# A change to a kernel

A Trainium2 kernel in raw Bass. Each change is traced through the code before it is run; then its result is given, and at the end why.

## The inputs

From the reference program:

~~~python
D_MODEL = 2048
BATCH = 1
SEQ = 256
DEPTH = 1
CHUNK = 64
Q_BLOCK = 128
MEM_LEN = 256
EPS = 1e-6
CONV_WIDTH = 1024
SHORT_CONV_K = 3
DIFF_HEADS = 8
DIFF_QK_DIM = 64
DIFF_V_DIM = 2 * DIFF_QK_DIM
DIFF_QK_WIDTH = DIFF_HEADS * 2 * DIFF_QK_DIM
DIFF_WIDTH = DIFF_HEADS * DIFF_V_DIM
CROSS_HEADS = 4
CROSS_HEAD_DIM = 256
CROSS_WIDTH = CROSS_HEADS * CROSS_HEAD_DIM
N_BRANCH = 3
D_FF = 5632
FFN_CONV_K = 3
IN_SPLITS = (CONV_WIDTH, CONV_WIDTH, CONV_WIDTH, DIFF_QK_WIDTH, DIFF_QK_WIDTH, DIFF_WIDTH, CROSS_WIDTH)
IN_WIDTH = sum(IN_SPLITS)
IN_OFFSETS = tuple(int(o) for o in np.cumsum(IN_SPLITS)[:-1])
kernel_name = "hybrid_gated_conv_diffattn_memxattn_block"
_drawn_inputs = setup_inputs
def setup_inputs(seed: int = 0) -> dict:
    key = jax.random.key(seed)
    ks = jax.random.split(key, 26)
    def nrm(k, shape, scale):
        return jax.random.normal(k, shape, jnp.float32) * scale
    def gain(k, shape):
        return 1.0 + 0.05 * jax.random.normal(k, shape, jnp.float32)
    L, D = DEPTH, D_MODEL
    return {
        "x": nrm(ks[0], (BATCH, SEQ, D), 1.0),
        "mem": nrm(ks[1], (BATCH, MEM_LEN, D), 1.0),
        "g_mix_pre": gain(ks[2], (L, D)),
        "w_in": nrm(ks[3], (L, D, IN_WIDTH), D ** -0.5),
        "w_gate": nrm(ks[4], (L, D, N_BRANCH * D), D ** -0.5),
        "b_gate": nrm(ks[5], (L, N_BRANCH * D), 0.02),
        "conv_w": nrm(ks[6], (L, SHORT_CONV_K, CONV_WIDTH), SHORT_CONV_K ** -0.5),
        "w_conv_out": nrm(ks[7], (L, CONV_WIDTH, D), CONV_WIDTH ** -0.5),
        "lambda_q1": nrm(ks[8], (L, DIFF_QK_DIM), 0.1),
        "lambda_k1": nrm(ks[9], (L, DIFF_QK_DIM), 0.1),
        "lambda_q2": nrm(ks[10], (L, DIFF_QK_DIM), 0.1),
        "lambda_k2": nrm(ks[11], (L, DIFF_QK_DIM), 0.1),
        "g_diff_sub": gain(ks[12], (L, DIFF_V_DIM)),
        "w_diff_out": nrm(ks[13], (L, DIFF_WIDTH, D), DIFF_WIDTH ** -0.5),
        "g_mem": gain(ks[14], (L, D)),
        "w_mem_kv": nrm(ks[15], (L, D, 2 * CROSS_WIDTH), D ** -0.5),
        "w_cross_out": nrm(ks[16], (L, CROSS_WIDTH, D), CROSS_WIDTH ** -0.5),
        "w_o": nrm(ks[17], (L, D, D), D ** -0.5),
        "g_mix_post": gain(ks[18], (L, D)),
        "g_ffn_pre": gain(ks[19], (L, D)),
        "w_up": nrm(ks[20], (L, D, 2 * D_FF), D ** -0.5),
        "ffn_conv_w": nrm(ks[21], (L, FFN_CONV_K, 2 * D_FF), FFN_CONV_K ** -0.5),
        "w_down": nrm(ks[22], (L, D_FF, D), D_FF ** -0.5),
        "g_ffn_post": gain(ks[23], (L, D)),
    }
def setup_inputs(seed=0):
    import zlib
    import numpy as np
    out = dict(_drawn_inputs(seed))
    spreads = {}
    factors = {'b_gate': 8.0, 'lambda_k1': 8.0, 'lambda_q2': 8.0, 'g_mem': 8.0}
    for name, (base, spread) in spreads.items():
        noise = np.random.default_rng([zlib.crc32(name.encode()), seed]).standard_normal(out[name].shape)
        drawn = base * np.exp(spread * noise) if base else spread * noise
        out[name] = __import__('jax').numpy.asarray(drawn.astype(out[name].dtype))
    for name, factor in factors.items():
        out[name] = (out[name] * factor).astype(out[name].dtype)
    return out
~~~

## The kernel

This version passes the check below. Parts that the changes do not touch are left out, as marked.

~~~python
from contextlib import ExitStack
import concourse.bass as bass
from concourse import mybir
F32 = mybir.dt.float32
F32R = mybir.dt.float32r
ALU = mybir.AluOpType
ACT = mybir.ActivationFunctionType
AX = mybir.AxisListType
P = 128
NT = 2
TOK = NT * P
CW = 512
BPC = CW // P
KB = 2
RING = 4
EPS = 1e-6
LAMBDA_INIT = 0.8 - 0.6 * 1.0
AHEAD = 1
MID = [(0, 0), (0, 1), (0, 2), (0, 3), (1, 0), (1, 1), (1, 2), (1, 3)]
SQ = 32
WARM = 6
def build_block_kernel(nc, x, mem, g_mix_pre, w_in, w_gate, b_gate, conv_w, w_conv_out,
                       lambda_q1, lambda_k1, lambda_q2, lambda_k2, g_diff_sub, w_diff_out,
                       g_mem, w_mem_kv, w_cross_out, w_o, g_mix_post,
                       g_ffn_pre, w_up, ffn_conv_w, w_down, g_ffn_post, out):
    D = x.shape[2]
    CONV = conv_w.shape[2]
    FF = w_down.shape[1]
    CROSS = w_cross_out.shape[1]
    DIFF = w_diff_out.shape[1]
    DH, DQK = 8, 64
    CH, CHD = 4, CROSS // 4
    DK = D // P
    HK = CONV // P
    FK = FF // P
    NCH = D // CW
    NUP = FF // CW
    GATE_OF = (0, 2, 1)
    assert x.shape[1] == TOK and mem.shape[1] == TOK and DIFF == DH * P and CONV == DIFF == CROSS
    in_cols = {"cb": 0, "cc": CONV, "cv": 2 * CONV, "dq": 3 * CONV, "dk": 4 * CONV, "dv": 5 * CONV, "xq": 6 * CONV}
    proj = [("mv", 0), ("mv", 1), ("mk", 0), ("mk", 1), ("xq", 0), ("xq", 1),
            ("cc", 0), ("cv", 0), ("cc", 1), ("cv", 1), ("cb", 0), ("cb", 1),
            ("dq", 0), ("dq", 1), ("dk", 0), ("dk", 1), ("dv", 0), ("dv", 1)]
    NP = len(proj)
    turned = [p for p in proj if p[0] in ("mk", "xq", "cv", "cb", "dq", "dk")]
    TI = {p: k for k, p in enumerate(turned)}
    X_COPY = [8, 13, 18, 23]
    X_LOAD = [8, 11, 14, 17]
    CROSS_STEP = 7
    T_MERGE = len(turned)
    CONVS = [p for p in turned if p[0] in ("cv", "cb")]
    R_MERGE = len(CONVS)
    MOVED = 16 * (P // SQ) ** 2
    CB = DK // KB
    OB = HK // KB
    DB = FK // KB
    DBV = -(-DB // RING) * RING
    SB = CB + OB
    N_BR = NP * CB
    N_O = N_BR + 3 * NCH * SB
    N_UP = N_O + NCH * CB
    N_DN = N_UP + 2 * NUP * CB
    E_BR = NP // 2
    E_O = E_BR + 3 * NCH
    E_UP = E_O + NCH // 2
    E_DN = E_UP + NUP
    with ExitStack() as ctx:
        def sem(name):
            return ctx.enter_context(nc.semaphore(name))
        K = 1024
        base = -(-nc.sbuf_base // 32) * 32
        CONST, CONST_SIZE = 48 * K, 3 * K + 512
        RA = CONST + CONST_SIZE
        RB = RA + 32 * K
        RD = RB + 32 * K
        RC = RD + 76 * K
        ctx.enter_context(nc.sbuf_tensor("arena", [P, (RC + 16 * K) // 4], F32))
# ... lines 78 to 83 stand in the diff
        def const(name, shape):
            n = 4
            for d in shape[1:]:
                n *= d
            o = cpos[0]
            cpos[0] += -(-n // 32) * 32
            assert cpos[0] <= CONST + CONST_SIZE
            return at(name, o, shape)
        ident = const("ident", [P, P])
        NV = 2 * DK + 3 * HK + 1
        gmem_v = const("gmem_v", [P, DK])
        vecs = const("vecs", [P, NV])
        up_taps = const("up_taps", [P, 3, 2 * FK])
        g_sub = const("g_sub", [P, 1])
        minus_half = const("minus_half", [P, NT])
        lam_dots = const("lam_dots", [P, 2])
        lam_exp = const("lam_exp", [P, 2])
        minus_lam = const("minus_lam", [P, 1])
        sq_mem = const("sq_mem", [P, NT])
        sq_x = const("sq_x", [P, NT])
        mean_sq = const("mean_sq", [P, NT])
        r_mem = const("r_mem", [P, NT])
        r_x = const("r_x", [P, NT])
        r_mix = const("r_mix", [P, NT])
        r_h2 = const("r_h2", [P, NT])
        r_out = const("r_out", [P, NT])
        sq_part = const("sq_part", [P, NT, NCH])
        sq_mix = const("sq_mix", [P, NT])
        sq_h2 = const("sq_h2", [P, NT])
        sq_part2 = const("sq_part2", [P, NT, NCH])
        sq_down = const("sq_down", [P, NT])
        top = const("top", [P, NT, 2])
        neg_top = const("neg_top", [P, NT, 2])
        psum_e = const("psum_e", [P, NT, 2])
        inv_e = const("inv_e", [P, NT, 2])
        lam_inv = const("lam_inv", [P, NT])
        sq_o = const("sq_o", [P, NT])
        ms_o = const("ms_o", [P, NT])
        r_o = const("r_o", [P, NT])
        table_warm = const("table_warm", [P, NT])
        g_pre_v, g_ffn_v = vecs[:, 0:DK], vecs[:, DK:2 * DK]
        taps_v = vecs[:, 2 * DK:2 * DK + 3 * HK]
        hT_hi = at("hT_hi", RA, [P, DK, TOK], F32R)
        hT_lo = at("hT_lo", RA + 16 * K, [P, DK, TOK], F32R)
        h2_hi, h2_lo = hT_hi, hT_lo
        y_down = at("y_down", RA, [P, NT, D])
        g_last = at("g_last", RA + 16 * K, [P, D])
        memT_hi = at("memT_hi", RB, [P, DK, TOK], F32R)
        memT_lo = at("memT_lo", RB + 16 * K, [P, DK, TOK], F32R)
        qT = at("qT", RB, [P, HK, TOK])
        kT = at("kT", RB + 8 * K, [P, HK, TOK])
        v_tok = at("v_tok", RB + 16 * K, [P, NT, DIFF])
        xqT = at("xqT", RB + 24 * K, [P, HK, TOK])
        mixT_hi = at("mixT_hi", RB, [P, DK, TOK], F32R)
        mixT_lo = at("mixT_lo", RB + 16 * K, [P, DK, TOK], F32R)
        mem_sb = at("mem_sb", RC, [P, NT, D])
        y_conv_hi = at("y_conv_hi", RC, [P, HK, TOK], F32R)
        y_conv_lo = at("y_conv_lo", RC + 8 * K, [P, HK, TOK], F32R)
        x_res = at("x_res", RC, [P, NT, D])
        x_sb = at("x_sb", RD, [P, NT, D])
# ... lines 144 to 188 left out
        kept_hi = [at(f"kept_hi{s}", RD + 16 * K + 4 * K * s, [P, KB, CW], F32R) for s in range(RING)] + w_hi
        kept_lo = [at(f"kept_lo{s}", RD + 44 * K + 4 * K * s, [P, KB, CW], F32R) for s in range(RING)] + w_lo
# ... lines 191 to 202 left out
        MID_T = [PS[:, 4 + p % 4, :].rearrange("p (b t) -> p b t", t=P) for p in range(len(MID))]
        TURN = PS[:, 4:6, :].rearrange("p b (c t) -> p (b c) t", t=TOK)
        SCORE = PS[:, 6:8, :]
        SCORE_T = PS[:, 6:8, :].rearrange("p b (c t) -> p (b c) t", t=TOK)
        mem_in = [sem(f"mem_in{g}") for g in range(NCH)]
        mem_first = sem("mem_first")
        x_in = [sem(f"x_in{g}") for g in range(NCH)]
        gmem_in, vec_in, lam_in, up_rows_in = (sem(n) for n in ("gmem_in", "vec_in", "lam_in", "up_rows_in"))
        bias_in, xres_in, gpost_in, glast_in = (sem(n) for n in ("bias_in", "xres_in", "gpost_in", "glast_in"))
        raw_in = [sem(f"raw_in{s}") for s in range(RING)]
        stream_pace = sem("stream_pace")
        norm_pace, act_pace = sem("norm_pace"), sem("act_pace")
        hi_ready = sem("hi_ready")
        lo_ready = sem("lo_ready")
        block_done = sem("block_done")
        evacuated = [sem("evacuated0"), sem("evacuated1")]
        ident_ready, zero_ready, const_turned, const_ready = (sem(n) for n in ("ident_ready", "zero_ready", "const_turned", "const_ready"))
        first_turned = sem("first_turned")
        first_hi = sem("first_hi")
        prep_turned, prep_hi, prep_lo = (sem(n) for n in ("prep_turned", "prep_hi", "prep_lo"))
        squares = sem("squares")
        rms_ready = sem("rms_ready")
        rms_mean = sem("rms_mean")
        lam_mul, lam_dot, lam_e, lam_ready = (sem(n) for n in ("lam_mul", "lam_dot", "lam_e", "lam_ready"))
        turned_done = sem("turned_done")
        turned_read = sem("turned_read")
        proj_in = sem("proj_in")
        merge_in = sem("merge_in")
        x_copied = sem("x_copied")
        x_moved_in = [sem("x_moved_in0"), sem("x_moved_in1")]
        tap0, tap1 = sem("tap0"), sem("tap1")
        yconv_hi, yconv_lo = sem("yconv_hi"), sem("yconv_lo")
        x_scores, x_top, x_exp, x_norm, x_inv = (sem(n) for n in ("x_scores", "x_top", "x_exp", "x_norm", "x_inv"))
        x_pT, x_pT_in, x_oT, x_hi, x_lo, x_max = (sem(n) for n in ("x_pT", "x_pT_in", "x_oT", "x_hi", "x_lo", "x_max"))
        d_qk, d_scores, d_mask, d_max, d_top, d_exp = (sem(n) for n in ("d_qk", "d_scores", "d_mask", "d_max", "d_top", "d_exp"))
        d_inv, d_scaled, d_a, d_a_in, d_aT, d_o = (sem(n) for n in ("d_inv", "d_scaled", "d_a", "d_a_in", "d_aT", "d_o"))
        d_o_in = sem("d_o_in")
        d_sq, d_ms, d_r, d_on, d_oT, d_hi, d_lo = (sem(n) for n in ("d_sq", "d_ms", "d_r", "d_on", "d_oT", "d_hi", "d_lo"))
        gate_ready, gated_sum, mix_hi = (sem(n) for n in ("gate_ready", "gated_sum", "mix_hi"))
        first_tile, mix_last = sem("first_tile"), sem("mix_last")
        mid_turned, mid_hi, mid_lo = (sem(n) for n in ("mid_turned", "mid_hi", "mid_lo"))
        up_out, up_turned, up_conv = (sem(n) for n in ("up_out", "up_squares", "up_conv"))
        up_in = [sem("up_in_gate"), sem("up_in_value")]
        mix_sq, mix_sum, x_new, h2_sq = (sem(n) for n in ("mix_sq", "mix_sum", "x_new", "h2_sq"))
        silu_done, prod_done, act_hi_done, act_lo_done = (sem(n) for n in ("silu_done", "prod_done", "act_hi_done", "act_lo_done"))
        down_first = sem("down_first")
        down_sq, down_y, down_sum, out_ready, out_stored = (sem(n) for n in ("down_sq", "down_y", "down_sum", "out_ready", "out_stored"))
        block = ctx.enter_context(nc.Block())
        def cols(w, k0, c0):
            return w[0, k0 * P:(k0 + KB) * P, bass.ds(c0, CW)].rearrange("(c p) n -> p c n", p=P)
        mix_order = ([(0, i) for i in range(CB - KB)] + [(1, i) for i in range(CB - KB)]
                     + [(c, i) for c in range(2) for i in range(CB - KB, CB)])
        def mix_block(c, i):
            return mix_order[CB * c + i] if c < 2 else (c, i)
        def gate_slot(j):
            return gate_conv[:, bass.ds(BPC * j, BPC), :]
        def value_slot(j):
            return value_conv[:, bass.ds(BPC * j, BPC), :]
        def gate_block(j, b):
            return gate_conv[:, bass.ds(BPC * j + b, 1), :].rearrange("p a t -> p (a t)")
# ... lines 263 to 270 stand in the diff
                if not isinstance(n, int) or n + i >= RING:
                    sp.wait_ge(lo_ready, n + i - RING + 1)
                    if not isinstance(n, int):
                        sp.sem_inc(stream_pace, 1)
                sp.dma_start(raw[i % RING][:], cols(w, k0, c0)).then_inc(raw_in[i % RING], 16)
            def mem_columns(c0, c1, landed):
                sp.dma_start(mem_sb[:, :, c0:c1], mem[0, :, c0:c1].rearrange("(t p) n -> p t n", p=P)).then_inc(landed, 16)
            def constants():
                for dst, src in ((vec_rows[0:DK, :], g_mix_pre[0].rearrange("(b p) -> b p", p=P)),
                                 (vec_rows[DK:2 * DK, :], g_ffn_pre[0].rearrange("(b p) -> b p", p=P)),
                                 (vec_rows[2 * DK:2 * DK + 3 * HK, :], conv_w[0].rearrange("k (b p) -> (k b) p", p=P)),
                                 (vec_rows[2 * DK + 3 * HK:NV, :], g_diff_sub)):
                    sp.dma_start(dst, src).then_inc(vec_in, 16)
                sp.dma_start(up_rows[0:2 * FK, :, :], ffn_conv_w[0].rearrange("k (b p) -> b k p", p=P)).then_inc(up_rows_in, 16)
                for n, l in enumerate((lambda_q1, lambda_k1, lambda_q2, lambda_k2)):
                    sp.dma_start(lam_rows[:, n, :], l[0].partition_broadcast(P)).then_inc(lam_in, 16)
            def move_cross(h, a):
                if a == 2:
                    sp.wait_ge(x_norm, h + 1)
                    if h:
                        sp.wait_ge(x_pT, h)
                for m in range(P // SQ):
                    sp.dma_start(p_moved[SQ * m:SQ * (m + 1), a, :, :].rearrange("p q n -> p (q n)"),
                                 p_stage[SQ * a:SQ * (a + 1), m, :, :].rearrange("p q n -> p (q n)")).then_inc(x_pT_in, 16)
            def move_squares_proj(c, a):
                k = TI[proj[c]]
                if a == 0:
                    sp.wait_ge(evacuated[c % 2], c // 2 + 1)
                    if k:
                        sp.wait_ge(turned_done, k)
                    else:
                        sp.wait_ge(x_copied, NCH)
                        sp.wait_ge(squares, 4)
                for m in range(P // SQ):
                    sp.dma_start(proj_moved[SQ * m:SQ * (m + 1), a, :, :].rearrange("p q n -> p (q n)"),
                                 proj_stage[SQ * a:SQ * (a + 1), m, :, :, :].rearrange("p b t n -> p (b t n)")).then_inc(proj_in, 16)
            def move_diff(q, a):
                if a == 2:
                    sp.wait_ge(d_a, q + 1)
                    if not isinstance(q, int):
                        sp.sem_inc(stream_pace, 1)
                    if not (isinstance(q, int) and q == 0):
                        sp.wait_ge(d_aT, q)
                        if not isinstance(q, int):
                            sp.sem_inc(stream_pace, 1)
                for m in range(P // SQ):
                    sp.dma_start(a_moved[SQ * m:SQ * (m + 1), a, :, :].rearrange("p q n -> p (q n)"),
                                 a_stage[SQ * a:SQ * (a + 1), m, :, :].rearrange("p q n -> p (q n)")).then_inc(d_a_in, 16)
            def move_heads(half, a):
                if a == 0:
                    sp.wait_ge(d_on, NCH * (half + 1))
                for m in range(P // SQ):
                    sp.dma_start(o_moved[SQ * m:SQ * (m + 1), a, :, :].rearrange("p q n -> p (q n)"),
                                 o_stage[SQ * a:SQ * (a + 1), m, :, :, :].rearrange("p h t n -> p (h t n)")).then_inc(d_o_in, 16)
            for c, (name, half) in enumerate(proj):
                for i in range(CB):
                    if c == 0 and i == 0:
                        mem_columns(0, KB * P, mem_first)
                    if name == "mk":
                        load(c * CB, i, w_mem_kv, i * KB, half * CW)
                    elif name == "mv":
                        load(c * CB, i, w_mem_kv, i * KB, CROSS + half * CW)
                    else:
                        load(c * CB, i, w_in, i * KB, in_cols[name] + half * CW)
# ... lines 335 to 348 left out
            def moves(r, j, q, i):
                if isinstance(j, int):
# ... lines 351 to 354 left out
            def move_merged(j, a):
                if a == 0:
                    sp.wait_ge(gated_sum, NCH + j + 1)
                    if not isinstance(j, int):
                        sp.sem_inc(stream_pace, 1)
                    sp.wait_ge(turned_done, T_MERGE + j)
                    if not isinstance(j, int):
                        sp.sem_inc(stream_pace, 1)
                for m in range(P // SQ):
                    sp.dma_start(merge_moved[SQ * m:SQ * (m + 1), a, :, :].rearrange("p q n -> p (q n)"),
                                 merge_stage[SQ * a:SQ * (a + 1), m, :, :, :].rearrange("p b t n -> p (b t n)")).then_inc(merge_in, 16)
            def branch_step(r, j):
                q = NCH * r + j
                n = N_BR + SB * q
                for i in range(CB):
                    load(n, i, w_gate, i * KB, GATE_OF[r] * D + j * CW)
                    moves(r, j, q, i)
                    if r == 1 and isinstance(j, int) and j == 0 and i in (5, 7):
                        t = (5, 7).index(i)
                        sp.wait_ge(block_done, N_BR + SB * NCH)
                        sp.dma_start(x_res[:, t, :], x[0, t * P:(t + 1) * P, :]).then_inc(xres_in, 16)
                    if i == 4:
                        sp.wait_ge(evacuated[0], E_BR + q)
                        if not isinstance(q, int):
                            sp.sem_inc(stream_pace, 1)
                        sp.dma_start(bias_bc[:], b_gate[0, bass.ds(GATE_OF[r] * D + j * CW, CW)].partition_broadcast(P)).then_inc(bias_in, 16)
                for i in range(OB):
                    load(n, CB + i, (w_conv_out, w_cross_out, w_diff_out)[r], i * KB, j * CW)
                    if r == 2 and not isinstance(j, int):
                        move_merged(j - 1, i)
                    moves(r, j, q, CB + i)
            for r in range(3):
                branch_step(r, 0)
                if r == 2:
                    sp.wait_ge(block_done, N_BR + SB * 2 * NCH)
                    sp.dma_start(g_post[:], g_mix_post[0, :].partition_broadcast(P)).then_inc(gpost_in, 16)
                if r == 1:
                    branch_step(r, 1)
                with sp.Fori(1 + (r == 1), NCH) as j:
                    branch_step(r, j)
            for j in range(NCH):
                for i in range(CB):
                    c, kb = mix_block(j, i)
                    load(N_O + j * CB, i, w_o, kb * KB, c * CW)
                    if 0 <= CB * j + i - 7 < P // SQ:
                        move_merged(NCH - 1, CB * j + i - 7)
            def move_squares(j, half, a):
                if a == 0:
                    sp.wait_ge(up_out, 2 * j + half + 1)
                    if not isinstance(j, int):
                        sp.sem_inc(stream_pace, 1)
                    if not (isinstance(j, int) and j == 0):
                        sp.wait_ge(up_turned, 2 * j + half - 1)
                        if not isinstance(j, int):
                            sp.sem_inc(stream_pace, 1)
                for m in range(P // SQ):
                    sp.dma_start(up_moved[half][SQ * m:SQ * (m + 1), a, :, :].rearrange("p q n -> p (q n)"),
                                 up_stage[half][SQ * a:SQ * (a + 1), m, :, :, :].rearrange("p b t n -> p (b t n)")).then_inc(up_in[half], 16)
            def up_step(j, jp):
                for half in range(2):
                    for i in range(CB):
                        load(N_UP + 2 * CB * j, half * CB + i, w_up, i * KB, half * FF + j * CW)
                        if jp is not None and i < P // SQ:
                            move_squares(jp, half, i)
            up_step(0, None)
# ... lines 420 to 428 stand in the diff
                        elif CB <= i < CB + P // SQ:
                            move_squares(NUP - 1, 1, i - CB)
                    if i == 6 and isinstance(j, int):
                        sp.wait_ge(block_done, N_DN)
                        sp.dma_start(g_last[:], g_ffn_post[0, :].partition_broadcast(P)).then_inc(glast_in, 16)
            down_chunk(0)
            with sp.Fori(1, NCH) as j:
                down_chunk(j)
            for t in range(NT):
                for g in range(NCH):
                    sp.wait_ge(out_ready, NCH * t + g + 1)
                    sp.dma_start(out[0, t * P:(t + 1) * P, g * CW:(g + 1) * CW],
                                 y_down[:, t, g * CW:(g + 1) * CW]).then_inc(out_stored, 16)
            sp.wait_ge(out_stored, 16 * NT * NCH)
        @block.gpsimd
        def _(pool):
            nc.gpsimd.memset(ident[:], 0.0).then_inc(zero_ready, 1)
            nc.gpsimd.memset(minus_half[:], -0.5).then_inc(zero_ready, 1)
            pool.wait_ge(zero_ready, 2)
            nc.gpsimd.affine_select(out=ident[:], in_=ident[:], compare_op=ALU.not_equal, fill=1.0, base=0,
                                    pattern=[[-1, P]], channel_multiplier=1).then_inc(ident_ready, 1)
            rms_count = [0]
            def rms(dst, sums, width, n=NT):
                nc.gpsimd.tensor_scalar(mean_sq[:, 0:n], sums, 1.0 / width, EPS, ALU.mult, ALU.add).then_inc(rms_mean, 1)
                rms_count[0] += 1
                pool.wait_ge(rms_mean, rms_count[0])
                nc.gpsimd.tensor_tensor(dst, mean_sq[:, 0:n], minus_half[:, 0:n], ALU.pow).then_inc(rms_ready, 1)
                pool.wait_ge(rms_ready, rms_count[0])
            pool.wait_ge(squares, 2)
            rms(r_mem[:], sq_mem[:], D)
            def move_x(g):
                pool.wait_ge(x_copied, g + 1)
                if g >= 2:
                    pool.wait_ge(prep_turned, NCH + g - 1)
                for a in range(P // SQ):
                    for m in range(P // SQ):
                        pool.dma_start(x_moved[g % 2][SQ * m:SQ * (m + 1), a, :, :].rearrange("p q n -> p (q n)"),
                                       x_stage[g % 2][SQ * a:SQ * (a + 1), m, :, :, :].rearrange("p b t n -> p (b t n)")).then_inc(x_moved_in[g % 2], 16)
            for g in range(NCH):
                move_x(g)
            pool.wait_ge(squares, 4)
            rms(r_x[:], sq_x[:], D)
            def head_rows(h):
                if not (isinstance(h, int) and h == 0):
                    pool.wait_ge(d_scores, h)
                nc.gpsimd.tensor_copy(qk_head[:, 0, :], qT[:, bass.ds(h, 1), :])
                nc.gpsimd.tensor_copy(qk_head[:, 1, :], kT[:, bass.ds(h, 1), :]).then_inc(d_qk, 1)
            def head_norm(h):
                pool.wait_ge(d_sq, h + 1)
                pool.sem_inc(norm_pace, 1)
                nc.gpsimd.tensor_scalar(ms_o[:], sq_o[:], 1.0 / P, EPS, ALU.mult, ALU.add).then_inc(d_ms, 1)
                pool.wait_ge(d_ms, h + 1)
                nc.gpsimd.tensor_tensor(r_o[:], ms_o[:], minus_half[:], ALU.pow).then_inc(d_r, 1)
                pool.wait_ge(d_r, h + 1)
            pool.wait_ge(turned_done, T_MERGE)
            pool.wait_ge(x_lo, CH)
            head_rows(0)
            with pool.Fori(1, DH) as h:
                head_rows(h)
                head_norm(h - 1)
            head_norm(DH - 1)
            for t in range(NT):
                pool.wait_ge(mix_sum, t + 1)
                rms(r_mix[:, t:t + 1], sq_mix[:, t:t + 1], D, 1)
            pool.wait_ge(h2_sq, 1)
            rms(r_h2[:], sq_h2[:], D)
            for t in range(NT):
                pool.wait_ge(down_sum, t + 1)
                rms(r_out[:, t:t + 1], sq_down[:, t:t + 1], D, 1)
        @block.scalar
        def _(act):
            act.dma_start(gmem_rows[0:DK, :], g_mem[0].rearrange("(b p) -> b p", p=P)).then_inc(gmem_in, 16)
            act.sem_inc(down_sq, AHEAD)
            act.sem_inc(hi_ready, 1)
# ... lines 503 to 509 stand in the diff
            def prepare(G, g, src, gains, dst, blocks=range(BPC)):
                if blocks[0] == 0 and G == 0:
                    act.wait_ge(first_turned, 1)
                else:
                    act.wait_ge(prep_turned, G + 1)
                for b in blocks:
                    last = nc.scalar.activation(dst[:, BPC * g + b, :], src[:, b, :], ACT.Copy,
                                                scale=gains[:, BPC * g + b:BPC * g + b + 1])
                    if b % KB == KB - 1:
                        last.then_inc(prep_hi, 1)
            def row_squares(n, src, dst, t):
                if n:
                    act.wait_ge(squares, n)
                nc.scalar.activation(junk_wide[:], src[:, t, :], ACT.Square, accum_out=dst[:, t:t + 1]).then_inc(squares, 1)
            def evacuate(c, n_end, dst, scale):
                act.wait_ge(block_done, n_end)
                for t in range(NT):
                    last = nc.scalar.activation(dst[:, t, :], ACC[c % 2][:, t, :], ACT.Copy, scale=scale[:, t:t + 1])
                last.then_inc(evacuated[c % 2], 1)
            def after_projection(c):
                name, half = proj[c]
                s = slice(half * CW, (half + 1) * CW)
                n_end = (c + 1) * CB
                if c == 0:
                    act.wait_ge(rms_ready, 1)
                if c == 4:
                    act.wait_ge(rms_ready, 2)
                if name == "mv":
                    evacuate(c, n_end, mv_tok[:, :, s], r_mem)
                elif name == "dv":
                    evacuate(c, n_end, v_tok[:, :, s], r_x)
                elif name == "cc":
                    if half:
                        act.wait_ge(evacuated[(c - 1) % 2], (c - 1) // 2 + 1)
                    evacuate(c, n_end, cc_sb, r_x)
                elif name != "cv":
                    if TI[proj[c]]:
                        act.wait_ge(proj_in, MOVED * TI[proj[c]])
                    scale = r_mem if name == "mk" else r_x
                    act.wait_ge(block_done, n_end)
                    for t in range(NT):
                        last = nc.scalar.activation(proj_stage[:, :, :, t, :], ACC[c % 2][:, t, :].rearrange("p (b m n) -> p m b n", b=BPC, n=SQ),
                                                    ACT.Copy, scale=scale[:, t:t + 1])
                    last.then_inc(evacuated[c % 2], 1)
            def first_tap(k, dst, taps):
                act.wait_ge(turned_done, k + 1)
                for b in range(BPC):
                    last = nc.scalar.activation(dst[:, b, :], proj_ch[:, b, :], ACT.Copy, scale=taps[b])
                last.then_inc(tap0, 1)
            def cross_exp(h):
                act.wait_ge(x_top, h + 1)
                for t in range(NT):
                    last = nc.scalar.activation(p_cross[:, t, :], PS[:, 6, t * TOK:(t + 1) * TOK], ACT.Exp,
                                                bias=neg_top[:, 0, t:t + 1], scale=CHD ** -0.5,
                                                accum_out=psum_e[:, 0, t:t + 1])
                last.then_inc(x_exp, 1)
            def move_cross(h, a):
                for m in range(P // SQ):
                    act.dma_start(p_moved[SQ * m:SQ * (m + 1), a, :, :].rearrange("p q n -> p (q n)"),
# ... lines 569 to 632 left out
            def merge_hi(j, src):
                act.wait_ge(turned_done, T_MERGE + j + 1)
                nc.scalar.activation(mixT_hi[:, bass.ds(BPC * j, BPC), :], src, ACT.Copy, scale=0.5).then_inc(mix_hi, 1)
            def branch_step(r, j, jp):
                q = NCH * r + j
                n = N_BR + SB * q
                for i in range(SB):
                    split(n, i)
                    if i == 3 and isinstance(q, int) and q == 0:
                        after_projection(NP - 1)
                    if i == 10 and r == 2 and jp is not None:
                        merge_hi(jp, merge_turned[:])
                    first = isinstance(j, int) and j == 0
                    if i == 0 and not (first and r == 0) and (first or r < 2):
# ... lines 647 to 651 left out
                    if isinstance(j, int) and (r, j, i) in ((1, 1, 9), (2, 0, 8)):
# ... lines 653 to 655 left out
                    if r < 2 and i in (7, 8):
                        if i == 7:
                            act.wait_ge(d_a, q + 1)
                            if not isinstance(q, int):
                                act.sem_inc(act_pace, 1)
                            if not (isinstance(q, int) and q == 0):
                                act.wait_ge(d_aT, q)
                                if not isinstance(q, int):
                                    act.sem_inc(act_pace, 1)
# ... lines 665 to 694 left out
            def split_kept(n, i, fresh=False):
                act.wait_ge(raw_in[i % RING], 4 * n + 16 * (i // RING + 1))
                if not (fresh and i < RING):
                    act.wait_ge(block_done, n + i - 2 * RING + 1)
                nc.scalar.activation(kept_hi[i][:], raw[i % RING][:], ACT.Copy).then_inc(hi_ready, 1)
# ... lines 700 to 748 left out
            def up_evacuate(j, half):
                act.wait_ge(block_done, N_UP + CB * (2 * j + half + 1))
                if isinstance(j, int) and j == 0:
# ... lines 752 to 758 left out
            def up_first_tap(j, half, dst):
                act.wait_ge(up_turned, 2 * j + half + 1)
                if not isinstance(j, int):
                    act.sem_inc(act_pace, 1)
                for b in range(BPC):
                    last = nc.scalar.activation(dst(j, b), turned_ch[:, b, :], ACT.Copy,
                                                scale=up_taps[:, 2, bass.ds(half * FK + BPC * j + b, 1)])
                last.then_inc(tap0, 1)
            def gate_done(j, i):
# ... lines 768 to 771 left out
                if i == 6:
                    act.wait_ge(up_conv, 2 * j + 1)
                    if not isinstance(j, int):
                        act.sem_inc(act_pace, 1)
                    nc.scalar.activation(gate_slot(j), gate_slot(j), ACT.Silu).then_inc(silu_done, 1)
            def value_done(j, i):
                if i == 3:
                    up_first_tap(j, 1, value_block)
                if i == 7:
                    act.wait_ge(prod_done, AHEAD + j + 1)
                    if not isinstance(j, int):
                        act.sem_inc(act_pace, 1)
                    nc.scalar.activation(act_hi[:, bass.ds(BPC * j, BPC), :], value_slot(j), ACT.Copy).then_inc(act_hi_done, 1)
            def up_step(j, jp):
                n = N_UP + 2 * CB * j
                if jp is None:
# ... lines 788 to 792 left out
                for i in range(CB):
                    split(n, CB + i)
                    if jp is not None:
# ... lines 796 to 801 left out
            def down_squares(jp):
                act.wait_ge(block_done, N_DN + DBV * (jp + 1))
                for t in range(NT):
                    act.wait_ge(down_sq, AHEAD + NT * jp + t)
                    nc.scalar.activation(down_junk[:], PS[:, bass.ds(NT * jp + t, 1), :].rearrange("p a n -> p (a n)"), ACT.Square,
                                         accum_out=sq_part2[:, t, bass.ds(jp, 1)]).then_inc(down_sq, 1)
            def down_chunk(j, jp):
                for i in range(DB):
                    split(N_DN + DBV * j, i, down_landed(j, i), 1 if i < DB - 1 else 1 + DBV - DB)
                    if jp is None:
# ... lines 812 to 819 left out
            for t in range(NT):
                if t == 0:
                    act.wait_ge(down_first, 1)
                else:
                    act.wait_ge(block_done, N_DN + DBV * NCH)
# ... lines 825 to 828 left out
        def _(dve):
            def split(n, i, inc=1):
                dve.wait_ge(hi_ready, n + i + 1)
                nc.vector.tensor_tensor(w_lo[i % RING][:], raw[i % RING][:], w_hi[i % RING][:].bitcast(F32),
                                        ALU.subtract).then_inc(lo_ready, inc)
# ... lines 834 to 842 left out
            dve.sem_inc(prod_done, AHEAD)
            dve.sem_inc(act_lo_done, AHEAD)
            dve.wait_ge(const_turned, 1)
            nc.vector.tensor_copy(gmem_v[:], PS[:, 0, 0:DK]).then_inc(const_ready, 1)
            dve.wait_ge(raw_in[0], 16)
            nc.vector.tensor_copy(w_hi[0][:], raw[0][:]).then_inc(first_hi, 1)
            dve.wait_ge(first_hi, 1)
            nc.vector.tensor_tensor(w_lo[0][:], raw[0][:], w_hi[0][:].bitcast(F32), ALU.subtract).then_inc(lo_ready, 1)
# ... lines 851 to 980 left out
            def gate_product(r, jp, q_prev):
                dve.wait_ge(block_done, N_BR + SB * (q_prev + 1))
                dve.wait_ge(gate_ready, q_prev + 1)
                first = r == 0
                for t in range(NT):
                    dst = merged[:, t, bass.ds(jp * CW, CW)] if first else gated[:, t, :]
# ... lines 987 to 989 left out
                if not first:
                    dve.wait_ge(evacuated[1], E_BR + q_prev + 1)
                    m = merged[:, :, bass.ds(jp * CW, CW)]
                    if r == 2:
                        dve.wait_ge(turned_done, T_MERGE + jp)
                    if r == 2:
                        for t in range(NT):
                            for b in range(BPC):
                                last = nc.vector.tensor_tensor(merge_stage[:, :, b, t, :],
                                                               merged[:, t, bass.ds(jp * CW + b * P, P)].rearrange("p (m n) -> p m n", n=SQ),
# ... lines 1000 to 1009 left out
            def merge_lo(j, src):
                dve.wait_ge(mix_hi, j + 1)
                nc.vector.scalar_tensor_tensor(out=mixT_lo[:, bass.ds(BPC * j, BPC), :].rearrange("p a t -> p (a t)"),
                                               in0=src.rearrange("p a t -> p (a t)"), scalar=0.5,
                                               in1=mixT_hi[:, bass.ds(BPC * j, BPC), :].bitcast(F32).rearrange("p a t -> p (a t)"),
                                               op0=ALU.mult, op1=ALU.subtract).then_inc(turned_read, 1)
            def branch_step(r, j, rp, jp):
                q = NCH * r + j
                n = N_BR + SB * q
                for i in range(SB):
                    split(n, i)
                    if i == 3 and rp is not None:
# ... lines 1022 to 1026 left out
                    if i == 2 and rp is not None and rp < 2:
                        if isinstance(j, int) and (r, j) == (1, 1):
                            dve.wait_ge(d_o_in, MOVED)
                        dve.wait_ge(d_r, q)
                        for t in range(NT):
                            last = nc.vector.tensor_scalar(o_stage[:, :, bass.ds(jp, 1), t, :].rearrange("p m h n -> p m (h n)"),
# ... lines 1033 to 1035 left out
                    if isinstance(j, int):
# ... lines 1037 to 1047 left out
                    if r < 2:
# ... lines 1049 to 1072 left out
                        if i == 10:
                            dve.wait_ge(d_a_in, MOVED * (q + 1))
                            if not (isinstance(q, int) and q == 0):
# ... lines 1076 to 1079 left out
                    if i == 11:
                        dve.wait_ge(block_done, n + CB)
                        dve.wait_ge(bias_in, 16 * (q + 1))
                        if rp is not None:
# ... lines 1084 to 1096 left out
            def split_kept(n, i):
                dve.wait_ge(hi_ready, n + i + 1)
                nc.vector.tensor_tensor(kept_lo[i][:], raw[i % RING][:], kept_hi[i][:].bitcast(F32), ALU.subtract).then_inc(lo_ready, 1)
# ... lines 1100 to 1123 left out
            def up_turn(j, half):
                dve.wait_ge(up_in[half], 16 * (P // SQ) ** 2 * (j + 1))
                if not (isinstance(j, int) and 2 * j + half == 0):
# ... lines 1127 to 1130 left out
            def up_tap(j, half, dst, m, done):
                for b in range(BPC):
                    d = dst(j, b)
                    last = nc.vector.scalar_tensor_tensor(out=d[:, 2 - m:TOK], in0=turned_ch[:, b, 0:TOK - 2 + m],
                                                          scalar=up_taps[:, m, bass.ds(half * FK + BPC * j + b, 1)],
# ... lines 1136 to 1146 left out
            def value_done(j, i):
# ... lines 1148 to 1159 left out
                if i == 7:
                    dve.wait_ge(act_hi_done, j + 1)
                    nc.vector.tensor_tensor(act_lo[:, bass.ds(BPC * j, BPC), :], value_slot(j),
                                            act_hi[:, bass.ds(BPC * j, BPC), :].bitcast(F32), ALU.subtract).then_inc(act_lo_done, 1)
# ... lines 1164 to 1215 left out
            def up_step(j, jp):
                n = N_UP + 2 * CB * j
                if jp is None:
# ... lines 1219 to 1223 left out
                for i in range(CB):
                    split(n, CB + i)
                    if jp is not None:
# ... lines 1227 to 1230 left out
            def down_out(jp):
                dve.wait_ge(down_sq, AHEAD + NT * (jp + 1))
                for t in range(NT):
                    last = nc.vector.tensor_tensor(y_down[:, t, bass.ds(jp * CW, CW)],
                                                   PS[:, bass.ds(NT * jp + t, 1), :].rearrange("p a n -> p (a n)"),
                                                   g_last[:, bass.ds(jp * CW, CW)], ALU.mult)
                last.then_inc(down_y, 1)
            def down_chunk(j, jp):
                for i in range(DB):
                    split(N_DN + DBV * j, i, 1 if i < DB - 1 else 1 + DBV - DB)
                    if jp is None:
# ... lines 1242 to 1264 left out
        def _(pe):
            def multiply(n, i, nblk, hi, lo, acc, inc=1, kb=None):
                pe.wait_ge(lo_ready, n + i + 1)
                for c in range(KB):
                    k = KB * (i if kb is None else kb) + c
                    first, last_k = k == 0, k == KB * nblk - 1
                    for t in range(NT):
                        s = slice(t * P, (t + 1) * P)
                        o = acc(t)
                        a_hi, a_lo, b_hi, b_lo = hi[:, k, s], lo[:, k, s], w_hi[i % RING][:, c, :], w_lo[i % RING][:, c, :]
                        nc.tensor.matmul(o, a_hi, b_hi, start=first, stop=False)
# ... lines 1276 to 1345 left out
            def branch_step(r, j, jp):
# ... lines 1347 to 1349 left out
                for i in range(SB):
# ... lines 1351 to 1358 left out
                    if r < 2:
# ... lines 1360 to 1366 left out
                        if i == 9:
                            pe.wait_ge(d_aT, q + 1)
                            if isinstance(q, int) and q == 0:
                                pe.wait_ge(evacuated[1], E_BR)
                            v0, v1 = (v_tok[:, kb, bass.ds(q * P, P)] for kb in range(2))
# ... lines 1372 to 1374 left out
            def multiply_out(n, i, hi, lo):
                pe.wait_ge(lo_ready, n + i + 1)
                for c in range(KB):
                    k = KB * (i - CB) + c
                    for t in range(NT):
                        s = slice(t * P, (t + 1) * P)
                        nc.tensor.matmul(ACC[1][:, t, :], hi[:, k, s], w_hi[i % RING][:, c, :], start=k == 0, stop=False)
                        nc.tensor.matmul(ACC[1][:, t, :], hi[:, k, s], w_lo[i % RING][:, c, :], start=False, stop=False)
                        last = nc.tensor.matmul(ACC[1][:, t, :], lo[:, k, s], w_hi[i % RING][:, c, :], start=False, stop=k == HK - 1)
# ... lines 1384 to 1390 left out
            def middle_turn(p):
# ... lines 1392 to 1397 left out
                for b in range(BPC):
                    c0 = (BPC * g + b) * P
                    last = nc.tensor.transpose(MID_T[p][:, b, :], x_res[:, t, c0:c0 + P], ident[:])
                last.then_inc(mid_turned, 1)
            def by_tile(n, a_hi, a_lo, acc, ready, after):
                for t in range(NT):
                    s = slice(t * P, (t + 1) * P)
                    for i in range(CB):
                        if t == 0:
                            pe.wait_ge(lo_ready, n + i + 1)
# ... lines 1408 to 1443 left out
            def up_step(j, jp):
                n = N_UP + 2 * CB * j
                if jp is None:
# ... lines 1447 to 1459 left out
            def last_blocks():
                n = N_DN + DBV * (NCH - 1)
                for t in range(NT):
                    o, s = PS[:, NT * (NCH - 1) + t, :], slice(t * P, (t + 1) * P)
                    for i in range(DB - RING, DB):
                        if t == 0:
                            pe.wait_ge(lo_ready, n + i + 1)
                        for c in range(KB):
                            k = KB * i + c
                            b_hi, b_lo = w_hi[i % RING][:, c, :], w_lo[i % RING][:, c, :]
# ... lines 1470 to 1472 left out
                        if t:
                            last.then_inc(block_done, 1 if i < DB - 1 else 1 + DBV - DB)
                        elif i == DB - 1:
                            last.then_inc(down_first, 1)
            def down_chunk(j, blocks, acc):
                for i in blocks:
                    if isinstance(j, int) and j == 0 and i % 2 == 0:
                        pe.wait_ge(act_lo_done, AHEAD + i // 2 + 1)
                    multiply(N_DN + DBV * j, i, DB, act_hi, act_lo, acc, 1 if i < DB - 1 else 1 + DBV - DB)
            pe.wait_ge(up_out, 2 * NUP - 1)
            down_chunk(0, range(DB), lambda t: PS[:, t, :])
            pe.wait_ge(up_out, 2 * NUP)
            with pe.Fori(1, NCH - 1) as j:
                down_chunk(j, range(DB), lambda t: PS[:, bass.ds(NT * j + t, 1), :].rearrange("p a n -> p (a n)"))
            down_chunk(NCH - 1, range(DB - RING), lambda t: PS[:, NT * (NCH - 1) + t, :])
            last_blocks()
_INS = ['x', 'mem', 'g_mix_pre', 'w_in', 'w_gate', 'b_gate', 'conv_w', 'w_conv_out', 'lambda_q1', 'lambda_k1',
        'lambda_q2', 'lambda_k2', 'g_diff_sub', 'w_diff_out', 'g_mem', 'w_mem_kv', 'w_cross_out', 'w_o',
        'g_mix_post', 'g_ffn_pre', 'w_up', 'ffn_conv_w', 'w_down', 'g_ffn_post']
# ... lines 1492 to 1506 left out
~~~

## The check

Each version is built for the chip and then run in the instruction-level simulator with its race detector on. The run must end, and the outputs must be finite and agree with the reference within bounds. A version can fail by a data race, a semaphore race, a deadlock, NaN or inf, wrong values, a read of memory that it has not written, or a refusal by the build. The simulator fills memory that was never written with NaN and refuses most reads of bytes that still belong to an earlier tile. The race detector takes semaphore waits and drains, with what follows from them, as order. Queue order serves between TensorE's matmuls and transposes, except in the row-tile case below; on another engine it does not order a compute instruction's write after an earlier compute instruction's read, whatever the distance. It also counts as data races, when nothing orders them, two engines on one PSUM bank and 32-partition quadrant, reads included; two matmuls from different row tiles of one tiling mode into one bank and quadrant; and two Pool instructions in which different Q7 cores both read or both write the same 16 partitions, the cores being counted from each operand's start partition. A wait on an engine's compute instruction covers its earlier compute instructions. Most reads of SBUF or PSUM bytes last written under another tensor's name are refused, padding included.

## Change 1, to the kernel above

~~~diff
--- before.py
+++ after.py
@@ -78,6 +78,7 @@
         def at(name, offset, shape, dt=F32):
             return nc.alloc_sbuf_tensor_at(name, shape, dt, offset=base + offset)
         raw = [at(f"raw{s}", 4 * K * s, [P, KB, CW]) for s in range(RING)]
+        raw_pair = [at(f"raw_pair{s}", 8 * K * s, [P, 2 * KB, CW]) for s in range(RING // 2)]
         w_hi = [at(f"w_hi{s}", 16 * K + 4 * K * s, [P, KB, CW], F32R) for s in range(RING)]
         w_lo = [at(f"w_lo{s}", 32 * K + 4 * K * s, [P, KB, CW], F32R) for s in range(RING)]
         cpos = [CONST]
@@ -263,8 +264,9 @@
         def value_block(j, b):
             return value_conv[:, bass.ds(BPC * j + b, 1), :].rearrange("p a t -> p (a t)")
         def down_landed(j, i):
-            per_chunk = len(range(i % RING, DB, RING))
-            return 4 * N_DN + 16 * (j * per_chunk + i // RING + 1)
+            first = i // 2 * 2
+            per_chunk = len(range(first % RING, DB, RING))
+            return 4 * N_DN + 16 * (j * per_chunk + first // RING + 1)
         @block.sync
         def _(sp):
             def load(n, i, w, k0, c0):
@@ -420,9 +422,16 @@
             up_step(1, 0)
             with sp.Fori(2, NUP) as j:
                 up_step(j, j - 1)
+            def load_pair(n, i, c0):
+                sp.wait_ge(lo_ready, n + i + 2 - RING)
+                if not isinstance(n, int):
+                    sp.sem_inc(stream_pace, 1)
+                sp.dma_start(raw_pair[i % RING // 2][:],
+                             w_down[0, i * KB * P:(i + 2) * KB * P, bass.ds(c0, CW)].rearrange("(c p) n -> p c n", p=P)).then_inc(raw_in[i % RING], 16)
             def down_chunk(j):
                 for i in range(DB):
-                    load(N_DN + DBV * j, i, w_down, i * KB, j * CW)
+                    if i % 2 == 0:
+                        load_pair(N_DN + DBV * j, i, j * CW)
                     if isinstance(j, int) and j == 0:
                         if i < P // SQ:
                             move_squares(NUP - 1, 0, i)
@@ -503,7 +512,10 @@
             act.wait_ge(zero_ready, 2)
             nc.scalar.activation(table_warm[:], minus_half[:], ACT.Exp)
             def split(n, i, landed=None, inc=1):
-                act.wait_ge(raw_in[i % RING], 4 * n + 16 * (i // RING + 1) if landed is None else landed)
+                if landed is None:
+                    act.wait_ge(raw_in[i % RING], 4 * n + 16 * (i // RING + 1))
+                else:
+                    act.wait_ge(raw_in[i % RING // 2 * 2], landed)
                 if not isinstance(n, int) or n + i >= RING:
                     act.wait_ge(block_done, n + i - RING + 1)
                 nc.scalar.activation(w_hi[i % RING][:], raw[i % RING][:], ACT.Copy).then_inc(hi_ready, inc)
~~~

### Trace

1. The hunks, in order.
 - `raw_pair` adds two names over bytes 0 to 16 K of the arena, where `raw` already stands.
 - `down_landed` now rounds `i` down to an even `first`, for the count and the slot.
 - `load_pair` replaces `load` in `down_chunk` on SP. It touches `lo_ready`, `stream_pace`, `raw_in[0]`, `raw_in[2]`, `raw_pair` and `w_down`.
 - `split` on the Scalar engine waits `raw_in[i % RING // 2 * 2]` when `landed` is given. It still reads `raw[i % RING]`.

2. Constants. FK = 5632/128 = 44 and KB = 2, so DB = 22 and DBV = 24. CB = 8, OB = 4 and SB = 12. N_BR = 18·8 = 144, N_O = 144 + 12·12 = 288, N_UP = 288 + 32 = 320, and NUP = 11 gives N_DN = 320 + 176 = 496.

3. Shapes and bytes. `raw[s]` is [128, 2, 512] fp32, 4096 bytes per partition, at 4 K·s. `raw_pair[s]` is [128, 4, 512], 8192 bytes, at 8 K·s. Pair 0 covers `raw[0]` and `raw[1]`, and pair 1 covers `raw[2]` and `raw[3]`. The end is 16 K, where `w_hi` begins, so there is no spill. The source rows are `i * KB * P` to `(i + 2) * KB * P`; for i = 20 that is 5120 to 5632, the end of `w_down`. After the rearrange it is [128, 4, 512], equal to the destination. Dimension 2c of the pair is block i and the upper two rows are block i + 1, matching the layout `raw[i]`, `raw[i+1]`. The values would be in the right bytes.

4. Does the pair load overwrite blocks still being read? It waits `lo_ready >= n + i + 2 - RING`, that is n + i − 2. For j = 0, i = 0 this is 494: blocks 0 to 493 have had their low part taken, and slots 0 and 1 last held blocks 492 and 493. For i = 2 it is 496, blocks 494 and 495. In the middle, i = 10 waits n + 8, blocks up to 7; slots 2 and 3 held blocks 6 and 7. At the next chunk, i = 0 waits n + 22 in the old n; block 20 leaves 21 and block 21 adds 3 to make 24, so the wait needs block 21. Slots 0 and 1 held blocks 20 and 21. The Vector subtract waits on `hi_ready`, so the Scalar read precedes it. Closed by `sp.wait_ge(lo_ready, n + i + 2 - RING)`.

5. Do the counts on `raw_in` agree? At entry each slot has had 496/4 = 124 loads, or 1984 = 4·N_DN. The expression `i % RING // 2 * 2` gives 0, 0, 2, 2. Slot 0 takes i = 0, 4, 8, 12, 16, 20, six loads a chunk; slot 2 takes 2, 6, 10, 14, 18, five. `len(range(first % RING, DB, RING))` gives 6 and 5. For j = 0: i = 0 and 1 wait 2000 on slot 0, i = 3 waits 2000 on slot 2, and i = 21 (first 20) waits 1984 + 96 = 2080. For j = 3, i = 20 the wait is 1984 + 16·(18 + 6) = 2368, the total of 24 pair loads on slot 0. The Trainium skill's page on DMA says only the full 16 means that all data has landed, and warns against two DMAs in flight on one semaphore. The next pair on a slot is issued only after `lo_ready` has covered the previous one, whose data was waited for, so one is in flight per semaphore. `raw_in[1]` and `raw_in[3]` stay at 1984 with no later wait printed in this stretch. No semaphore race.

6. Can the later wait of the even load deadlock? The old odd load waited n + i + 1 − 3 = n + i − 2, the very value the pair now waits for. The moves interleaved: `move_squares(NUP - 1, 0, i)` at i = 0..3 and half 1 at i = 8..11. The last of half 0 formerly followed a wait of n, and now follows load_pair at i = 2, also n. The last of half 1 formerly followed n + 8, and now follows i = 10, also n + 8. Only the earlier moves of a group shift by one block, and `up_turn` waits for all sixteen DMAs of the group (16·16). For the last chunk, `last_blocks` holds blocks 18 to 21; the pair for 20 and 21 waits for block 17's low part only. No new cycle in the printed lines.

7. `stream_pace` is raised once per pair when `n` is not an integer, as `load` does per block. No wait on it is printed; a wait, if any, is in omitted lines. Nothing here decides a failure.

8. Who writes the bytes under the name that is read? After the change the down stage's DMA destination is `raw_pair[i % RING // 2][:]`, so tensor `raw_pair0` is the last writer of bytes 0 to 8 K. The first consumer is `nc.scalar.activation(w_hi[i % RING][:], raw[i % RING][:], ACT.Copy)`, which reads tensor `raw0`. The next is the Vector `split`, which takes `raw[i % RING][:]` again. `at` calls `alloc_sbuf_tensor_at` anew each time, so `raw_pair0` and `raw0` are separate tensors, not two views of one.

9. Is that refused? The stated check says that most reads of bytes last written under another tensor's name are refused. Could an intermediate write restore the name? Within `down_chunk` the only printed write to these bytes is `load_pair`; the `load` calls with `raw` as destination all ended in the up stage. Does the surrounding code give a counter-example? `kept_hi` ends with `+ w_hi`, the same handles, and `h2_hi, h2_lo = hT_hi, hT_lo` reuses handles too. The region reused under a fresh name as `x_res` at RC is written by its own DMA under that name. Nothing printed reads through one name what was written through another. So the read of `raw0` at down block 0, j = 0, meets bytes owned by `raw_pair0`. The suspicion stands.

10. Timing of the fault. All earlier stages run unchanged, with `landed` None keeping the old wait. The DMA for blocks 0 and 1 lands, `raw_in[0]` reaches 2000, the Scalar engine passes its wait and its copy reads `raw0`. This occurs on every schedule. Ordering, counts and values would otherwise be right, so no race, deadlock or wrong value comes before it.

11. Forecast. The arithmetic of the pairing closes in steps 3 to 6. The one certain fault is that `raw_pair` writes what `raw` reads, under separate tensor names. The version is expected to fail at the first down-projection split by a refused read of bytes belonging to another tensor.

Verdict before the run: it reads memory that it has not written, or goes out of bounds (chance of passing: 6 in 100).

### Result

The version read memory that it had not written, or went out of bounds.

~~~text
RuntimeError: Attempt to read data for sbuf tensor raw0_49 (id: 7) accessed memory that's potentially conflicting with
  - raw_pair0_53 (line 79, 
~~~

## Trying a fix

Steps 8 and 9 found it: the message's `raw0_49` is the tensor read and `raw_pair0_53`, from line 79, the conflicting one; the rest is cut. Both down-stage splits, Scalar and Vector, must read through `raw_pair`; earlier stages rightly keep `raw`.

~~~diff
--- before.py
+++ after.py
@@ -80,4 +80,5 @@
         raw = [at(f"raw{s}", 4 * K * s, [P, KB, CW]) for s in range(RING)]
         raw_pair = [at(f"raw_pair{s}", 8 * K * s, [P, 2 * KB, CW]) for s in range(RING // 2)]
+        raw_half = [raw_pair[s // 2][:, s % 2 * KB:(s % 2 + 1) * KB, :] for s in range(RING)]
         w_hi = [at(f"w_hi{s}", 16 * K + 4 * K * s, [P, KB, CW], F32R) for s in range(RING)]
         w_lo = [at(f"w_lo{s}", 32 * K + 4 * K * s, [P, KB, CW], F32R) for s in range(RING)]
@@ -519,5 +520,6 @@
                 if not isinstance(n, int) or n + i >= RING:
                     act.wait_ge(block_done, n + i - RING + 1)
-                nc.scalar.activation(w_hi[i % RING][:], raw[i % RING][:], ACT.Copy).then_inc(hi_ready, inc)
+                src = raw[i % RING][:] if landed is None else raw_half[i % RING]
+                nc.scalar.activation(w_hi[i % RING][:], src, ACT.Copy).then_inc(hi_ready, inc)
             def prepare(G, g, src, gains, dst, blocks=range(BPC)):
                 if blocks[0] == 0 and G == 0:
@@ -840,7 +842,8 @@
         @block.vector
         def _(dve):
-            def split(n, i, inc=1):
+            def split(n, i, inc=1, paired=False):
                 dve.wait_ge(hi_ready, n + i + 1)
-                nc.vector.tensor_tensor(w_lo[i % RING][:], raw[i % RING][:], w_hi[i % RING][:].bitcast(F32),
+                src = raw_half[i % RING] if paired else raw[i % RING][:]
+                nc.vector.tensor_tensor(w_lo[i % RING][:], src, w_hi[i % RING][:].bitcast(F32),
                                         ALU.subtract).then_inc(lo_ready, inc)
             def prepare(G, g, src, gains, hi, lo, blocks=range(BPC)):
@@ -1250,5 +1253,5 @@
             def down_chunk(j, jp):
                 for i in range(DB):
-                    split(N_DN + DBV * j, i, 1 if i < DB - 1 else 1 + DBV - DB)
+                    split(N_DN + DBV * j, i, 1 if i < DB - 1 else 1 + DBV - DB, True)
                     if jp is None:
                         gate_done(NUP - 1, i)
~~~

Every down block is now written and read under `raw_pair`: slots 0 to 3 map to halves 0, 1, 0, 1 of pairs 0, 0, 1, 1, with the same bytes and the same shape [128, 2, 512]. No semaphore count or space total moves. The remaining risk is an ordering fault of the paired load that the refusal hid, or a left-out reader of `raw` in the down stage; the printed waits make both unlikely. Chance of passing: 88 in 100.

The patched version passed the check.

The run passed, in the simulator only, with no chip run. It confirms the naming cause. It does not show which split was refused first, though the Vector split waits for `hi_ready`, which the Scalar split raises, so the Scalar read comes first. The change to one split was not run without the change to the other. No byte, wait or instruction order moves, so the patch only quiets the check over a program that does the same; the pair loads stay and nothing is given up. "must read through `raw_pair`" is too strong: one tensor sliced for both names would serve.

## Why change 1 failed

The deciding rule is the check's own: most reads of bytes last written under another tensor's name are refused, the Scalar split's read of `raw0` included. Before the change, `load` wrote `raw[i % RING][:]`, the name that both splits read. Only the checker objects as far as the printed code shows: the reader waits for the full 16, which the Trainium skill's DMA page says means that all data has landed.

The trace in hindsight. Steps 8 and 9 decided it. Step 3's "Dimension 2c of the pair is block i" is false; indices 0 and 1 of the pair's second dimension are block i, and 2 and 3 are block i + 1. Step 6 is loose where it says that the earlier moves of a group shift by one block: those at `i` = 0, 2, 8 and 10 do, and those at 1 and 9 follow the same wait as before. Step 6's absence of a cycle and step 7's `stream_pace` rest partly on left-out lines. The failing run stopped too early to settle either; the patched version keeps the same pair loads and waits, so the simulator met no deadlock or semaphore race there.

To carry over. When a change adds a second allocated name over existing bytes, check that every read of those bytes goes through the name under which they were last written, or that both names are slices of one allocated tensor.
